# A change to a kernel

A Trainium2 kernel in Tile. Each change is traced through the code before it is run; then its result is given, and at the end why.

## The inputs

From the reference program:

~~~python
D_MODEL = 1024
BATCH = 1
SEQ = 512
DEPTH = 1
DEC_BATCH = 8
DEC_SEQ = 8
PAST_LEN = 4096
PAGE_SIZE = 128
N_HEADS_A = 8
HEAD_DK = 128
HEAD_DV = 128
D_QK = N_HEADS_A * HEAD_DK
D_VA = N_HEADS_A * HEAD_DV
D_CONV = 2 * D_QK + D_VA
CONV_W = 4
DELTA_CHUNK = 64
MLP_CHUNK = 128
N_GROUPS_B = 8
D_B = 1024
GROUP_DIM_B = D_B // N_GROUPS_B
D_FF = ((8 * D_MODEL // 3 + 255) // 256) * 256
SPLIT_POINTS = (D_CONV,
                D_CONV + D_VA,
                D_CONV + D_VA + N_HEADS_A,
                D_CONV + D_VA + 2 * N_HEADS_A,
                D_CONV + D_VA + 2 * N_HEADS_A + 2 * D_B)
D_IN = D_CONV + D_VA + 2 * N_HEADS_A + 2 * D_B + 2 * D_MODEL
kernel_name = "hybrid_gdn_chunkmlp_decoder_step"
_drawn_inputs = setup_inputs
def setup_inputs(seed: int = 0) -> dict:
    key = jax.random.key(seed)
    ks = jax.random.split(key, 24)
    f32 = jnp.float32
    def nrm(k, shape, scale):
        return jax.random.normal(k, shape, f32) * scale
    def gain(k, shape):
        return 1.0 + 0.05 * jax.random.normal(k, shape, f32)
    dt = jax.random.uniform(ks[8], (DEPTH, N_HEADS_A), f32, 0.001, 0.1)
    return {
        "x_prompt": nrm(ks[0], (BATCH, SEQ, D_MODEL), 1.0),
        "x_sample": nrm(ks[1], (DEC_BATCH, DEC_SEQ, D_MODEL), 1.0),
        "state_delta": nrm(ks[2], (DEPTH, DEC_BATCH, N_HEADS_A, HEAD_DK, HEAD_DV), 0.1),
        "state_conv": nrm(ks[3], (DEPTH, DEC_BATCH, CONV_W - 1, D_CONV), 1.0),
        "norm_pre_mix": gain(ks[4], (DEPTH, D_MODEL)),
        "w_in": nrm(ks[5], (DEPTH, D_MODEL, D_IN), D_MODEL ** -0.5),
        "conv_w": nrm(ks[6], (DEPTH, CONV_W, D_CONV), CONV_W ** -0.5),
        "a_log": jnp.log(jax.random.uniform(ks[7], (DEPTH, N_HEADS_A), f32, 1.0, 16.0)),
        "dt_bias": jnp.log(jnp.expm1(dt)),
        "delta_norm_w": gain(ks[9], (DEPTH, HEAD_DV)),
        "sgu_ln_w": gain(ks[10], (DEPTH, D_B)),
        "sgu_ln_b": nrm(ks[11], (DEPTH, D_B), 0.02),
        "w_spatial": nrm(ks[12], (DEPTH, N_GROUPS_B, MLP_CHUNK, MLP_CHUNK), MLP_CHUNK ** -0.5),
        "b_spatial": 1.0 + 0.1 * jax.random.normal(ks[13], (DEPTH, N_GROUPS_B, MLP_CHUNK), f32),
        "w_proj_a": nrm(ks[14], (DEPTH, D_VA, D_MODEL), D_VA ** -0.5),
        "w_proj_b": nrm(ks[15], (DEPTH, D_B, D_MODEL), D_B ** -0.5),
        "w_out": nrm(ks[16], (DEPTH, D_MODEL, D_MODEL), D_MODEL ** -0.5),
        "norm_post_mix": gain(ks[17], (DEPTH, D_MODEL)),
        "norm_pre_ffn": gain(ks[18], (DEPTH, D_MODEL)),
        "w_ffn_in": nrm(ks[19], (DEPTH, D_MODEL, 2 * D_FF), D_MODEL ** -0.5),
        "w_ffn_out": nrm(ks[20], (DEPTH, D_FF, D_MODEL), D_FF ** -0.5),
        "norm_post_ffn": gain(ks[21], (DEPTH, D_MODEL)),
    }
def setup_inputs(seed=0):
    import zlib
    import numpy as np
    out = dict(_drawn_inputs(seed))
    spreads = {}
    factors = {'sgu_ln_b': 2.835}
    for name, (base, spread) in spreads.items():
        noise = np.random.default_rng([zlib.crc32(name.encode()), seed]).standard_normal(out[name].shape)
        drawn = base * np.exp(spread * noise) if base else spread * noise
        out[name] = __import__('jax').numpy.asarray(drawn.astype(out[name].dtype))
    for name, factor in factors.items():
        out[name] = (out[name] * factor).astype(out[name].dtype)
    return out
~~~

## The kernel

This version passes the check below. Parts that the changes do not touch are left out, as marked.

~~~python
from contextlib import ExitStack
import concourse.bass as bass
import concourse.tile as tile
from concourse import mybir
F32 = mybir.dt.float32
F32R = mybir.dt.float32r
BF16 = mybir.dt.bfloat16
AF = mybir.ActivationFunctionType
ALU = mybir.AluOpType
P = 128
D = 1024
KT = 8
NS = 64
NP = 512
T = NS + NP
HALF = T // 2
H = 8
DFF = 2816
FT = DFF // P
NB = 32
EPS = 1e-6
C_Q, C_K, C_V, C_Z, C_AB, C_U, C_VM, C_GA, C_GB = 0, 1024, 2048, 3072, 4096, 4112, 5136, 6160, 7184
CONSTS = ["ident", "ones", "triu", "mneg", "triu_s", "ones_s", "mneg_s", "tril_s", "seqm", "seqm4"]
# ... lines 24 to 51 left out
HOST_CONSTS, CONST_OFF = _host_consts()
def tcol(t):
    return (0, NS) if t == 0 else (NS + P * (t - 1), P)
def build(tc, I, O):
    with ExitStack() as ctx:
        _build(ctx, tc, I, O)
def _build(ctx, tc, I, O):
    nc = tc.nc
    V, S, G, TE = nc.vector, nc.scalar, nc.gpsimd, nc.tensor
    ld = nc.sync.dma_start
    st = nc.gpsimd.dma_start
    x_p, x_s = I["x_prompt"][0], I["x_sample"].rearrange("s t d -> (s t) d")
    w_in = I["w_in"][0]
    def pool(name, bufs, **kw):
        return tc.tile_pool(name=name, bufs=bufs, **kw)
# ... lines 67 to 73 left out
    def mmt():
        return mm.tile([P, 512], F32, name="mmps", tag="mmps")
    def bank():
        return pg.tile([P, 512], F32, name="bank", tag="bank")
    def ev(w=T):
        return evp.tile([P, 603], F32, name="ev", tag="ev")[:, :w]
    def tt(out, a, b, op):
        V.tensor_tensor(out=out, in0=a, in1=b, op=op)
    def stt(out, a, s, b, op0, op1):
        V.scalar_tensor_tensor(out=out, in0=a, scalar=s, in1=b, op0=op0, op1=op1)
    def ts(out, a, s1, op0, s2=None, op1=None):
        if op1 is None:
            V.tensor_scalar(out=out, in0=a, scalar1=s1, scalar2=None, op0=op0)
        else:
            V.tensor_scalar(out=out, in0=a, scalar1=s1, scalar2=s2, op0=op0, op1=op1)
    def act(out, a, f, scale=1.0, accum=None):
        S.activation(out=out, in_=a, func=f, scale=scale, accum_out=accum)
    def rsqrt(out, a, eps, tmp, root=None):
        ts(a, a, eps, ALU.add)
        act(out, a, AF.Sqrt)
        V.reciprocal(out=out, in_=out)
        tt(tmp, out, out, ALU.mult)
        tt(tmp, tmp, a, ALU.mult)
        ts(tmp, tmp, -0.5, ALU.mult, 1.5, ALU.add)
        tt(out, out, tmp, ALU.mult)
        if root is not None:
            tt(root, out, a, ALU.mult)
    con = cst.tile([P, HOST_CONSTS.shape[1]], F32, name="con")
    def c(n):
        o, (r, w) = CONST_OFF[n]
        return con[:r, o:o + w]
    ident = c("ident")
# ... lines 106 to 108 left out
    for t in range(5):
        _, n = tcol(t)
        xt0[t] = p0.tile([P, D], F32, name=f"xt{t}", tag="xt")
        ld(out=xt0[t][:n], in_=x_s if t == 0 else x_p[(t - 1) * P:t * P])
        if t == 0:
            ld(out=con, in_=I["consts"])
    NROW = 121
    feat = p0.tile([P, P], F32, name="feat", bufs=1)
# ... lines 117 to 120 left out
    ps = bank()
    TE.transpose(ps[:, 0:113], feat[0:113], ident[0:113, 0:113])
    fcol = cst.tile([P, 113], F32, name="fcol")
    V.tensor_copy(fcol, ps[:, 0:113])
    def convc(tap, tile_i):
        return fcol[:, tap * 24 + tile_i:tap * 24 + tile_i + 1]
    def npm(k):
        return fcol[:, 96 + k:97 + k]
    def npf(k):
        return fcol[:, 104 + k:105 + k]
    dnw = fcol[:, 112:113]
    dtb = cst.tile([P, 2, H], F32, name="dtb")
    st(out=dtb[:, 0], in_=I["dt_bias"][0].partition_broadcast(P))
    st(out=dtb[:, 1], in_=I["a_log"][0].partition_broadcast(P))
    def norm_tile(src, n, junk, sm):
        src = src if isinstance(src, list) else [src]
        w = D // len(src)
        ss = sm.tile([P, 5], F32, name="ss", tag="ss")
        for q, a in enumerate(src):
            act(junk[:n, q * w:(q + 1) * w], a[:n], AF.Square, scale=1.0 / 32.0, accum=ss[:n, 3 * q:3 * q + 1])
        if len(src) == 2:
            tt(ss[:n, 0:1], ss[:n, 0:1], ss[:n, 3:4], ALU.add)
        rsqrt(ss[:n, 1:2], ss[:n, 0:1], EPS, ss[:n, 2:3])
        return ss[:, 1:2]
    def split_fm(src, t, hi, lo, wcol):
        o, n = tcol(t)
        for q in range(2):
            ps = bank()
            for j in range(4):
                k = 4 * q + j
                TE.transpose(ps[:, j * P:j * P + n], src[:n, k * P:(k + 1) * P], ident[:n, :n])
            for j in range(4):
                k = 4 * q + j
                act(hi[k][:, o:o + n], ps[:, j * P:j * P + n], AF.Copy, scale=wcol(k))
                stt(lo[k][:, o:o + n], ps[:, j * P:j * P + n], wcol(k), hi[k][:, o:o + n], ALU.mult, ALU.subtract)
    def fm_tiles(p, nm, tag, n=KT):
        hi = [p.tile([P, T], F32R, name=f"{nm}h{k}", tag=tag) for k in range(n)]
        lo = [p.tile([P, T], F32R, name=f"{nm}l{k}", tag=tag) for k in range(n)]
        return hi, lo
    xh, xl = fm_tiles(xk, "x", "xk")
    for t in range(5):
        _, n = tcol(t)
        junk = p0.tile([P, D], F32, name="junk", tag="junk", bufs=1)
        r = norm_tile(xt0[t], n, junk, p0)
        xs = p0.tile([P, D], F32, name="xs", tag="xs", bufs=2)
# ... lines 166 to 168 left out
    def wsplit(raw, hi, lo):
        S.copy(out=hi, in_=raw)
        tt(lo, raw, hi, ALU.subtract)
    def wunit(w, col, k0, nk):
        raw = wp.tile([P, KT, P], F32, name="wraw", tag="wraw", bufs=2)
        ld(out=raw[:, :nk], in_=w[k0 * P:(k0 + nk) * P, col:col + P].rearrange("(k p) m -> p k m", p=P))
        hi = wp.tile([P, KT, P], F32R, name="whi", tag="whi")
        lo = wp.tile([P, KT, P], F32R, name="wlo", tag="wlo")
        wsplit(raw[:, :nk], hi[:, :nk], lo[:, :nk])
        return hi, lo
    def fm(w, col, hi, lo, evac, nk=KT):
        def part(ps, hf, wh, wl, k0, n):
            for j in range(n):
                k = k0 + j
                for i, (a, b) in enumerate(((wh, hi), (wh, lo), (wl, hi))):
                    TE.matmul(ps[:, :HALF], lhsT=a[:, j, :], rhs=b[k][:, hf * HALF:(hf + 1) * HALF],
                              start=(k == 0 and i == 0), stop=(k == nk - 1 and i == 2))
        pss = [mmt(), mmt()]
        for k0 in range(0, nk, KT):
            n = min(KT, nk - k0)
            wh, wl = wunit(w, col, k0, n)
            for hf in range(2):
                part(pss[hf], hf, wh, wl, k0, n)
                if k0 + n == nk:
                    evac(hf, pss[hf], slice(hf * HALF, (hf + 1) * HALF))
    def split(src, hi, lo):
        S.copy(out=hi, in_=src)
        tt(lo, src, hi, ALU.subtract)
    gbd = dr.tile([KT, P, T], F32, name="gbd")
    gad = dr.tile([KT, P, T], F32, name="gad")
    pgd = dr.tile([KT, P, T], F32, name="pgd")
    def gate(col, dst, m):
        sg = ev()
        fm(w_in, col + m * P, xh, xl, lambda hf, ps, sl: act(sg[:, sl], ps[:, :HALF], AF.Sigmoid))
        st(out=dst[m], in_=sg)
    NGB = 4
    for m in range(NGB):
# ... lines 206 to 208 left out
    vtm = gv.tile([P, 5, D], F32, name="vtm")
    wst = gv.tile([P, 8, P], F32, name="wst")
    wbt = gv.tile([NS, 8, NS], F32, name="wbt")
    bsp = gv.tile([P, 8, P], F32, name="bsp")
    st(out=bsp.rearrange("p g i -> p (g i)"),
       in_=I["b_spatial"].rearrange("l g i -> l (g i)")[0].partition_broadcast(P))
    ab = cst.tile([P, 5, 16], F32, name="ab")
    NV = 1040
    CH = ((0, 346), (346, 694), (694, 1040))
    pw = ExitStack()
    wv = pw.enter_context(pool("wv", 1))
    lnw = wv.tile([P, 2, D], F32, name="lnw")
# ... lines 221 to 223 left out
    for k in range(KT):
        raw = wv.tile([P, NV], F32, name="vraw", tag="vraw", bufs=2)
        ld(out=raw[:, 0:D], in_=w_in[k * P:(k + 1) * P, C_VM:C_VM + D])
        ld(out=raw[:, D:NV], in_=w_in[k * P:(k + 1) * P, C_AB:C_AB + 16])
        hi = wv.tile([P, NV], F32R, name=f"vh{k}")
        lo = wv.tile([P, NV], F32R, name=f"vl{k}")
# ... lines 230 to 232 left out
    for t in range(5):
# ... lines 234 to 246 left out
        bs = wv.tile([P, 2, 6], F32, name="bs", tag="bs", bufs=2)
        mv = wv.tile([P, 4], F32, name="mv", tag="mv", bufs=2)
        for q in range(2):
            V.bn_stats(out=bs[:n, q], in_=vt[:, q * 512:(q + 1) * 512])
        V.bn_aggr(out=mv[:n, 0:2], in_=bs[:n])
# ... lines 252 to 259 left out
    wsn = wv.tile([P, 8, P], F32, name="wsn")
    st(out=wsn, in_=I["w_spatial"][0].rearrange("g i j -> i g j"))
    wbn = wv.tile([NS, 8, 8], F32, name="wbn")
    for s in range(8):
        st(out=wbn[s * 8:(s + 1) * 8], in_=I["w_spatial"][0, :, 0:8, 0:8].rearrange("g i j -> i g j"))
    wbe = wv.tile([NS, 8, NS], F32, name="wbe")
# ... lines 266 to 269 left out
        ps = bank()
# ... lines 271 to 274 left out
    ps = bank()
# ... lines 276 to 281 left out
    def okt(nm, dt=F32):
        return ok.tile([P, T], dt, name=nm, tag="ok")
    gat = cst.tile([P, 12, 5, H], F32, name="gat")
    X, E1, Z, Z2, GL, BETA, GC, EGN, EKD, SSK, SSQ, SSO = (gat[:, i] for i in range(12))
    a_, b_ = ab[:, :, 0:H], ab[:, :, H:16]
    def bc5(x):
        return x.unsqueeze(1).broadcast_to([P, 5, H])
    tt(X, a_, bc5(dtb[:, 0]), ALU.add)
    stt(E1, X, -1.0, X, ALU.mult, ALU.max)
    act(E1, E1, AF.Exp, scale=-1.0)
    ts(Z, E1, 2.0, ALU.add)
    V.reciprocal(out=Z, in_=Z)
# ... lines 294 to 304 left out
    act(BETA, b_, AF.Exp, scale=-1.0)
    ts(BETA, BETA, 1.0, ALU.add)
    V.reciprocal(out=BETA, in_=BETA)
    G.memset(gat[:, 6:12], 1.0)
    gm_s = cst.tile([NS, 8, H], F32, name="gm_s")
    tt(gm_s, GL[:NS, 0].unsqueeze(1).broadcast_to([NS, 8, H]), c("seqm").unsqueeze(2).broadcast_to([NS, 8, H]),
       ALU.mult)
    ps = bank()
# ... lines 313 to 324 left out
    EGL = cst.tile([P, 4, H], F32, name="egl")
    EGS = cst.tile([P, 8, H], F32, name="egs")
# ... lines 327 to 332 left out
    ps = bank()
# ... lines 334 to 336 left out
    gcd = dr.tile([H, T], F32, name="gcd")
# ... lines 338 to 340 left out
    obh, obl = [], []
    for g in range(8):
        ug = ev()
        fm(w_in, C_U + g * P, xh, xl, lambda hf, ps, sl: act(ug[:, sl], ps[:, :HALF], AF.Gelu))
        pm = bank()
        for cc in range(4):
            TE.matmul(pm[:, cc * P:(cc + 1) * P], lhsT=vtm[:, 1 + cc, g * P:(g + 1) * P], rhs=wst[:, g],
                      start=True, stop=True)
        pss = bank()
        TE.matmul(pss[:, :NS], lhsT=vtm[:NS, 0, g * P:(g + 1) * P], rhs=wbt[:, g], start=True, stop=True)
# ... lines 351 to 361 left out
    for m in range(KT):
        sg = ev()
        if m < NGB:
            ld(out=sg, in_=gbd[m])
        def evac(hf, ps, sl):
            if m < NGB:
                tt(sg[:, sl], ps[:, :HALF], sg[:, sl], ALU.mult)
            else:
                S.copy(out=sg[:, sl], in_=ps[:, :HALF])
        fm(I["w_proj_b"][0], m * P, obh, obl, evac)
        st(out=pgd[m], in_=sg)
    gd = ExitStack()
    dp = gd.enter_context(pool("dp", 1))
    HG = 4
    def dt_(shape, nm, bufs=1, dt=F32):
        return dp.tile(shape, dt, name=nm, tag=nm, bufs=bufs)
# ... lines 378 to 381 left out
        ps = bank()
# ... lines 383 to 385 left out
    NM = 4 * HG
    XT = dt_([P, NM, P], "XT")
    XS = dt_([NS, HG, NS], "XS")
    XH = dt_([P, NM, NS], "XH")
    ZT = dt_([P, 8 * 136], "ZT")
    PRE = [dt_([P, 611], f"pre{i}") for i in range(2)]
    for z in [XT, XS, XH, ZT] + [p_[:, 0:3] for p_ in PRE]:
        G.memset(z, 0.0)
    oF = [None] * H
    def v4(a):
        return a.rearrange("p (a b) -> p a b", b=P)
    def ck(cc):
        return slice(NS + cc * P, NS + (cc + 1) * P)
    def jk():
        return dt_([P, P], "jk", 2, BF16)
    def qkv(h0, F, part, hh):
        ti = part * 8 + h0 + hh
        pre = PRE[ti % 2]
        sv = pre[:, 515:603].rearrange("p (s e) -> p s e", e=11)
        V.tensor_copy(sv[:, :, 0:3], sct[:, ti].rearrange("p (s e) -> p s e", e=3))
        psc = []
        def evac(hf, ps, sl):
            if hf == 0:
                S.copy(out=sv[:, :, 3:11], in_=ps[:, :NS].rearrange("p (s e) -> p s e", e=8))
                S.copy(out=pre[:, 3:227], in_=ps[:, NS:HALF])
            else:
                S.copy(out=pre[:, 227:515], in_=ps[:, :HALF])
                psc.append(ps[:27, 320:448])
        fm(w_in, ti * P, xh, xl, evac)
        psc = psc[0]
        lv = dt_([P, 27], "lv", 1)
        V.tensor_copy(lv.rearrange("p (q e) -> p q e", e=3),
                      pre[:, 512:611].rearrange("p (q e) -> p q e", e=11)[:, :, 0:3])
        TE.transpose(psc, lv, ident)
        acc = ev(603)
        act(acc[:, 0:600], pre[:, 0:600], AF.Copy, scale=convc(0, ti))
        for tap in range(1, 4):
            stt(acc[:, 0:600], pre[:, tap:tap + 600], convc(tap, ti), acc[:, 0:600], ALU.mult, ALU.add)
        f = okt(f"f{part}_{h0 + hh}")
        act(f[:, NS:], acc[:, 0:512], AF.Silu)
        act(f[:, :NS].rearrange("p (s e) -> p s e", e=8),
            acc[:, 515:603].rearrange("p (s e) -> p s e", e=11)[:, :, 0:8], AF.Silu)
        F[part, hh] = f
        csn = dt_([27, P], "csn", 1)
        V.tensor_copy(csn, psc)
        f0 = part * D + (h0 + hh) * P
        st(out=O["sc_p"][0, 0][:, f0:f0 + P], in_=csn[0:3])
        st(out=O["sc_s"][0].rearrange("s r f -> (s r) f")[:, f0:f0 + P], in_=csn[3:27])
    class Delta:
        pass
    def delta(h0):
        F = {}
        hs = range(HG)
        sel = lambda a: a[:, :, h0:h0 + HG]
        Kd, Vp, an = {}, {}, {}
        L = Delta()
        def key_tiles():
            return [lambda hh=hh: qkv(h0, F, 1, hh) for hh in hs]
        def alloc():
            L.Kds = dt_([NS, HG, P], "Kds")
            L.sm = sm = dt_([P, 13, 5, HG], "sm", 1)
            L.smf = sm.rearrange("p a t h -> p a (t h)")
            L.IRK, L.FQ = sm[:, 6], sm[:, 7]
            L.CC, L.SCL, L.TMP, L.TM2 = (sm[:, i] for i in (8, 9, 10, 11))
            L.at = dt_([P, NM, P], "at")
            L.ats = dt_([NS, HG, NS], "rq")
            L.vo = dt_([P, HG, P], "vo")
            L.Vps, L.oS = L.vo[:NS], L.vo[NS:P]
            L.ans = dt_([NS, HG, NS], "ans")
        def decay(hh):
            h = h0 + hh
            gcr = ev()
            st(out=gcr, in_=gcd[h].partition_broadcast(P))
            de = ev()
            stt(de[:NS, :NS], gcr[:NS, :NS], GC[:NS, 0, h:h + 1], c("mneg_s"), ALU.subtract, ALU.min)
            for cc in range(4):
                stt(de[:, ck(cc)], gcr[:, ck(cc)], GC[:, 1 + cc, h:h + 1], c("mneg"), ALU.subtract, ALU.min)
            act(de[:NS, :NS], de[:NS, :NS], AF.Exp)
            act(de[:, NS:], de[:, NS:], AF.Exp)
            return gcr, de
        def prep_k(hh):
            h = h0 + hh
            ps = bank()
            TE.transpose(ps[:NS, 0:P], F[1, hh][:, :NS], ident)
            act(jk()[:NS], ps[:NS, 0:P], AF.Square, accum=SSK[:NS, 0, h:h + 1])
            ts(L.Kds[:, hh], ps[:NS, 0:P], EKD[:NS, 0, h:h + 1], ALU.mult)
            tp = bank()
            for cc in range(4):
                TE.transpose(tp[:, cc * P:(cc + 1) * P], F[1, hh][:, ck(cc)], ident)
            for cc in range(4):
                act(jk(), tp[:, cc * P:(cc + 1) * P], AF.Square, accum=SSK[:, 1 + cc, h:h + 1])
            Kd[hh] = dt_([P, 4, P], "Kd", HG)
            tt(Kd[hh], v4(tp), EKD[:, 1:5, h:h + 1].broadcast_to([P, 4, P]), ALU.mult)
        def norm_k():
            V.tensor_copy(L.sm[:, 0], sel(SSK))
            rsqrt(L.smf[:, 2], L.smf[:, 0], EPS, L.smf[:, 4], L.smf[:, 6])
            tt(L.CC, L.sm[:, 2], L.sm[:, 2], ALU.mult)
            tt(L.CC, L.CC, sel(BETA), ALU.mult)
        def gram(hh):
            _, de = decay(hh)
            pgs = bank()
            TE.matmul(pgs[:NS, 0:NS], lhsT=F[1, hh][:, :NS], rhs=F[1, hh][:, :NS], start=True, stop=True)
            stt(L.ats[:, hh], pgs[:NS, 0:NS], L.CC[:NS, 0, hh:hh + 1], de[:NS, :NS], ALU.mult, ALU.mult)
            pk = bank()
            for cc in range(4):
                TE.matmul(pk[:, cc * P:(cc + 1) * P], lhsT=F[1, hh][:, ck(cc)], rhs=F[1, hh][:, ck(cc)],
                          start=True, stop=True)
            for cc in range(4):
                stt(L.at[:, hh * 4 + cc], pk[:, cc * P:(cc + 1) * P], L.CC[:, 1 + cc, hh:hh + 1], de[:, ck(cc)],
                    ALU.mult, ALU.mult)
        def invert():
            at, ats = L.at, L.ats
            NE = NM * 4 + 2 * HG
            d1 = dr.tile([NE, NB, NB], F32, name=f"d1_{h0}")
            d2 = dr.tile([2, NE, NB, NB], F32, name=f"d2_{h0}")
# ... lines 501 to 562 left out
            for q in range(0, NM, 8):
                pp = bank().rearrange("p (m c) -> p m c", c=NS)
                for m in range(8):
                    TE.matmul(pp[0:64, m], lhsT=p2[64:P, q + m], rhs=XT[64:P, q + m, 64:P], start=True, stop=True)
                ts(XT[0:64, q:q + 8, 64:P], pp[0:64], -1.0, ALU.mult)
            yield
        def val(hh):
            qkv(h0, F, 2, hh)
            ps = bank()
            TE.transpose(ps[:NS, 0:P], F[2, hh][:, :NS], ident)
            ts(L.Vps[:, hh], ps[:NS, 0:P], L.IRK[:NS, 0, hh:hh + 1], ALU.mult)
            tv = bank()
            for cc in range(4):
                TE.transpose(tv[:, cc * P:(cc + 1) * P], F[2, hh][:, ck(cc)], ident)
            Vp[hh] = dt_([P, 4, P], "Vp", HG)
            tt(Vp[hh], v4(tv), L.IRK[:, 1:5, hh:hh + 1].broadcast_to([P, 4, P]), ALU.mult)
        def query(hh):
            h = h0 + hh
            qkv(h0, F, 0, hh)
            gcr, de = decay(hh)
            sq = bank()
            TE.matmul(sq[NS:P, 0:P], lhsT=F[0, hh][:, :NS], rhs=ident, start=True, stop=True)
            TE.matmul(sq[:NS, P:P + NS], lhsT=F[1, hh][:, :NS], rhs=F[0, hh][:, :NS], start=True, stop=True)
            act(jk()[NS:P], sq[NS:P, 0:P], AF.Square, accum=SSQ[NS:P, 0, h:h + 1])
            tt(L.ans[:, hh], sq[:NS, P:P + NS], de[:NS, :NS], ALU.mult)
            tq = bank()
            for cc in range(4):
                TE.transpose(tq[:, cc * P:(cc + 1) * P], F[0, hh][:, ck(cc)], ident)
            for cc in range(4):
                act(jk(), tq[:, cc * P:(cc + 1) * P], AF.Square, accum=SSQ[:, 1 + cc, h:h + 1])
            pq = bank()
            for cc in range(4):
                TE.matmul(pq[:, cc * P:(cc + 1) * P], lhsT=F[1, hh][:, ck(cc)], rhs=F[0, hh][:, ck(cc)],
                          start=True, stop=True)
            an[hh] = dt_([P, NP], "an", HG)
            tt(an[hh], pq, de[:, NS:], ALU.mult)
            act(gcr, gcr, AF.Exp)
            tt(F[0, hh], F[0, hh], gcr, ALU.mult)
        def norm_q():
            V.tensor_copy(L.sm[:, 1], sel(SSQ))
            rsqrt(L.smf[:, 3], L.smf[:, 1], EPS, L.smf[:, 5])
            ts(L.FQ, L.sm[:, 3], P ** -0.5, ALU.mult)
        zv = ZT.rearrange("p (s c) -> p s c", c=136)
        def sample(q):
            pr = (2 * q, 2 * q + 1)
            Vps, oS, CC = L.Vps, L.oS, L.CC
            Si = {}
            px = bank()
            for i, hh in enumerate(pr):
                Si[i] = dt_([P, 8, P], "Si", 2)
                ld(out=Si[i], in_=I["state_delta"][0, :, h0 + hh].rearrange("s k v -> k s v"))
                for o_, f in ((0, F[1, hh]), (NS, F[0, hh])):
                    V.tensor_copy(zv[:, :, o_:o_ + 8], f[:, :NS].rearrange("p (s e) -> p s e", e=8))
                for s in range(8):
                    TE.matmul(px[:, i * P:(i + 1) * P], lhsT=ZT[:, s * P:(s + 1) * P], rhs=Si[i][:, s],
                              start=(s == 0), stop=(s == 7))
            yield
            rq = dt_([P, 2, P], "rq", 1)
            for i, hh in enumerate(pr):
                stt(rq[:NS, i], px[:NS, i * P:(i + 1) * P], EGN[:NS, 0, h0 + hh:h0 + hh + 1], Vps[:, hh],
                    ALU.mult, ALU.add)
            S.copy(out=rq[NS:P], in_=px[NS:P, 0:256].rearrange("p (a b) -> p a b", b=P))
            for i, hh in enumerate(pr):
                TE.matmul(px[:NS, 256 + i * P:256 + (i + 1) * P], lhsT=XS[:, hh], rhs=rq[:NS, i], start=True, stop=True)
            w2 = dt_([NS, 2, P], "w2s", 1)
            tt(w2, px[:NS, 256:512].rearrange("p (a b) -> p a b", b=P),
               CC[:NS, 0, pr[0]:pr[0] + 2].unsqueeze(2).broadcast_to([NS, 2, P]), ALU.mult)
            for i, hh in enumerate(pr):
                TE.matmul(px[NS:P, i * P:(i + 1) * P], lhsT=L.ans[:, hh], rhs=w2[:, i], start=True, stop=True)
            yield
            tt(oS[:, pr[0]:pr[0] + 2], px[NS:P, 0:256].rearrange("p (a b) -> p a b", b=P), rq[NS:P], ALU.add)
            for i, hh in enumerate(pr):
                h = h0 + hh
                act(jk()[NS:P], oS[:, hh], AF.Square, accum=SSO[NS:P, 0, h:h + 1])
                we = dt_([NS, 4, P], "xe")
                tt(we, w2[:, i].unsqueeze(1).broadcast_to([NS, 4, P]), c("seqm4").unsqueeze(2).broadcast_to([NS, 4, P]),
                   ALU.mult)
                for z in range(2):
                    ps = bank()
                    rows = slice(32 * z, 32 * z + 32)
                    TE.matmul(ps, lhsT=L.Kds[rows, hh], rhs=we[rows].rearrange("p s v -> p (s v)"), start=True, stop=True)
                    for s in range(4):
                        sq = 4 * z + s
                        stt(Si[i][:, sq], Si[i][:, sq], EGS[:, sq, h:h + 1], ps[:, s * P:(s + 1) * P], ALU.mult, ALU.add)
                st(out=O["sd_s"][0, :, h].rearrange("s k v -> k s v"), in_=Si[i])
                yield
        def scan():
            CC = L.CC
            L.oR = oR = dt_([P, HG, 4, P], "at")
            St = {q: dt_([P, 2, P], "St", 2) for q in range(2)}
            for cc in range(4):
                for q in range(2):
                    pr = (2 * q, 2 * q + 1)
                    S0 = St[q]
                    pA = bank()
                    Rw = {}
                    if cc == 0:
                        for i, hh in enumerate(pr):
                            Rw[i] = Vp[hh][:, 0]
                    else:
                        for i, hh in enumerate(pr):
                            TE.matmul(pA[:, i * P:(i + 1) * P], lhsT=F[1, hh][:, ck(cc)], rhs=S0[:, i],
                                      start=True, stop=True)
                        R = dt_([P, 2, P], "R", 2)
                        for i, hh in enumerate(pr):
                            stt(R[:, i], pA[:, i * P:(i + 1) * P], EGN[:, 1 + cc, h0 + hh:h0 + hh + 1], Vp[hh][:, cc],
                                ALU.mult, ALU.add)
                            Rw[i] = R[:, i]
                    for i, hh in enumerate(pr):
                        TE.matmul(pA[:, 256 + i * P:256 + (i + 1) * P], lhsT=XT[:, hh * 4 + cc], rhs=Rw[i],
                                  start=True, stop=True)
                    w2 = dt_([P, 2, P], "w2", 2)
                    for i, hh in enumerate(pr):
                        act(w2[:, i], pA[:, 256 + i * P:256 + (i + 1) * P], AF.Copy, scale=CC[:, 1 + cc, hh:hh + 1])
                    pB = bank()
                    for i, hh in enumerate(pr):
                        TE.matmul(pB[:, i * P:(i + 1) * P], lhsT=Kd[hh][:, cc], rhs=w2[:, i], start=True, stop=True)
                    pO = pA
                    for i, hh in enumerate(pr):
                        o_ = pO[:, i * P:(i + 1) * P]
                        if cc:
                            TE.matmul(o_, lhsT=F[0, hh][:, ck(cc)], rhs=S0[:, i], start=True, stop=False)
                        TE.matmul(o_, lhsT=an[hh][:, cc * P:(cc + 1) * P], rhs=w2[:, i], start=(cc == 0), stop=True)
                    if cc == 0:
                        V.tensor_copy(S0.rearrange("p a b -> p (a b)"), pB[:, 0:256])
                    else:
                        for i, hh in enumerate(pr):
                            stt(S0[:, i], S0[:, i], EGL[:, cc, h0 + hh:h0 + hh + 1], pB[:, i * P:(i + 1) * P],
                                ALU.mult, ALU.add)
                    for i, hh in enumerate(pr):
                        act(jk(), pO[:, i * P:(i + 1) * P], AF.Square, accum=SSO[:, 1 + cc, h0 + hh:h0 + hh + 1])
                        S.copy(out=oR[:, hh, cc], in_=pO[:, i * P:(i + 1) * P])
                    yield
                if cc % 2 == 0:
                    yield from sample(cc // 2)
            for q in range(2):
                st(out=O["sd_p"][0, 0, h0 + 2 * q:h0 + 2 * q + 2].rearrange("h k v -> k h v"), in_=St[q])
        def output():
            oR, oS, TMP, SCL, FQ = L.oR, L.oS, L.TMP, L.SCL, L.FQ
            tt(TMP, FQ, FQ, ALU.mult)
            tt(TMP, TMP, sel(SSO), ALU.mult)
            ts(TMP, TMP, 1.0 / P, ALU.mult)
            rsqrt(SCL, TMP, EPS, L.TM2)
            tt(SCL, SCL, FQ, ALU.mult)
            tt(oS, oS, SCL[NS:P, 0].unsqueeze(2).broadcast_to([NS, HG, P]), ALU.mult)
            for hh in hs:
                oF[h0 + hh] = okt(f"oF{h0 + hh}")
            ps = bank()
            for hh in hs:
                TE.transpose(ps[:, hh * NS:(hh + 1) * NS], oS[:, hh], ident[NS:P, NS:P])
            for hh in hs:
                act(oF[h0 + hh][:, :NS], ps[:, hh * NS:(hh + 1) * NS], AF.Copy, scale=dnw)
            for hh in hs:
                tt(oR[:, hh], oR[:, hh], SCL[:, 1:5, hh:hh + 1].broadcast_to([P, 4, P]), ALU.mult)
                ps = bank()
                for cc in range(4):
                    TE.transpose(ps[:, cc * P:(cc + 1) * P], oR[:, hh, cc], ident)
                act(oF[h0 + hh][:, NS:], ps, AF.Copy, scale=dnw)
# ... lines 721 to 725 left out
    def ztile(h):
        sg = ev()
        def evac(hf, ps, sl):
            act(sg[:, sl], ps[:, :HALF], AF.Silu)
            tt(sg[:, sl], sg[:, sl], oF[h][:, sl], ALU.mult)
        fm(w_in, C_Z + h * P, xh, xl, evac)
        oah[h], oal[h] = okt(f"oah{h}", F32R), okt(f"oal{h}", F32R)
        split(sg, oah[h], oal[h])
    def gate_b_late(m):
        pbt = ev()
        ld(out=pbt, in_=pgd[m])
        sg = ev()
        def evac(hf, ps, sl):
            act(sg[:, sl], ps[:, :HALF], AF.Sigmoid)
            tt(sg[:, sl], sg[:, sl], pbt[:, sl], ALU.mult)
        fm(w_in, C_GB + m * P, xh, xl, evac)
        st(out=pgd[m], in_=sg)
    def weave(gen, tiles, steps):
        n, done = len(tiles), 0
        for i, _ in enumerate(gen):
            while done < n and done * steps < (i + 1) * n:
                tiles[done]()
                done += 1
        for t_ in tiles[done:]:
            t_()
    dA, dB = delta(0), delta(4)
    ga = [lambda m=m: gate(C_GA, gad, m) for m in range(KT)]
    gb = [lambda m=m: gate_b_late(m) for m in range(NGB, KT)]
    zt = [lambda h=h: ztile(h) for h in range(H)]
    def keys(d):
        d.alloc()
        for hh in range(HG):
            d.prep_k(hh)
        d.norm_k()
        for hh in range(HG):
            d.gram(hh)
    def fill(d):
        return [lambda hh=hh: d.val(hh) for hh in range(HG)] + [lambda hh=hh: d.query(hh) for hh in range(HG)]
    def chain(*gens):
        for g in gens:
            yield from g
    def stage(f):
        f()
        yield
    for t_ in dA.key_tiles():
        t_()
    keys(dA)
    weave(dA.invert(), fill(dA) + [dA.norm_q] + gb[:4], 12)
    weave(chain(dA.scan(), stage(dA.output), stage(lambda: keys(dB))), ga[:1] + dB.key_tiles() + ga[1:4], 18)
    weave(dB.invert(), fill(dB) + [dB.norm_q] + ga[4:], 12)
    weave(chain(dB.scan(), stage(dB.output)), zt[:4], 17)
    for t_ in zt[4:]:
        t_()
    gd.close()
    mh, ml = fm_tiles(xk, "m", "xk")
    for m in range(KT):
        ga, pb_ = ev(), ev()
        ld(out=ga, in_=gad[m])
        ld(out=pb_, in_=pgd[m])
        def evac(hf, ps, sl):
            tt(ga[:, sl], ps[:, :HALF], ga[:, sl], ALU.mult)
            tt(ga[:, sl], ga[:, sl], pb_[:, sl], ALU.add)
            split(ga[:, sl], mh[m][:, sl], ml[m][:, sl])
        fm(I["w_proj_a"][0], m * P, oah, oal, evac)
    x1p = ctx.enter_context(pool("x1p", 1, side="right"))
    x1 = x1p.tile([P, 5, D], F32, name="x1")
    wo = ExitStack()
    wop = wo.enter_context(pool("wop", 1, side="right"))
    npx = wop.tile([P, D], F32, name="npx")
    st(out=npx, in_=I["norm_post_mix"][0].partition_broadcast(P))
    woh, wol = [], []
    for k in range(KT):
        raw = wp.tile([P, KT, P], F32, name="wraw", tag="wraw", bufs=2).rearrange("p k m -> p (k m)")
        ld(out=raw, in_=I["w_out"][0, k * P:(k + 1) * P])
        if k < KT - 1:
            hi = wop.tile([P, D], F32R, name=f"oh{k}")
            lo = wop.tile([P, D], F32R, name=f"ol{k}")
        else:
            hi = wp.tile([P, KT, P], F32R, name="whi", tag="whi").rearrange("p k m -> p (k m)")
            lo = wp.tile([P, KT, P], F32R, name="wlo", tag="wlo").rearrange("p k m -> p (k m)")
        wsplit(raw, hi, lo)
        woh.append(hi)
        wol.append(lo)
    hh_, hl_ = fm_tiles(ok, "h", "ok")
    for t in range(5):
        o, n = tcol(t)
        xt = wop.tile([P, D], F32, name="xr", tag="xr", bufs=2)
        ld(out=xt[:n], in_=x_s if t == 0 else x_p[(t - 1) * P:t * P])
        ps = (mmt(), bank())
        for k in range(KT):
            for i, (a, b) in enumerate(((mh, woh), (mh, wol), (ml, woh))):
                for q in range(2):
                    TE.matmul(ps[q], lhsT=a[k][:, o:o + P], rhs=b[k][:, q * 512:(q + 1) * 512],
                              start=(k == 0 and i == 0), stop=(k == KT - 1 and i == 2))
        r = norm_tile([p_[:, :] for p_ in ps], n, x1[:, t], wop)
        for q in range(2):
            qs = slice(q * 512, (q + 1) * 512)
            stt(x1[:n, t, qs], ps[q][:n], r[:n], npx[:n, qs], ALU.mult, ALU.mult)
        tt(x1[:n, t], x1[:n, t], xt[:n], ALU.add)
        r = norm_tile(x1[:, t], n, xt, wop)
        ts(xt[:n], x1[:n, t], r[:n], ALU.mult)
        split_fm(xt, t, hh_, hl_, npf)
    wo.close()
    fp = ctx.enter_context(pool("fp", 2, side="right"))
    ah = [(xk if k < 16 else fp).tile([P, T], F32R, name=f"ah{k}", tag="xk" if k < 16 else f"ah{k}",
                                      bufs=16 if k < 16 else 1) for k in range(FT)]
    al = [fp.tile([P, T], F32R, name=f"al{k}", tag=f"al{k}", bufs=1) for k in range(FT)]
    wfi = I["w_ffn_in"][0]
    for m in range(FT):
        sg = ev()
        fm(wfi, m * P, hh_, hl_, lambda hf, ps, sl: act(sg[:, sl], ps[:, :HALF], AF.Silu))
        def evac(hf, ps, sl):
            tt(sg[:, sl], ps[:, :HALF], sg[:, sl], ALU.mult)
            split(sg[:, sl], ah[m][:, sl], al[m][:, sl])
        fm(wfi, DFF + m * P, hh_, hl_, evac)
    okc.close()
    gt = ctx.enter_context(pool("gt", 2))
    ytm = gt.tile([P, 5, D], F32, name="ytm", bufs=1)
    nfx = gt.tile([P, D], F32, name="nfx", bufs=1)
    st(out=nfx, in_=I["norm_post_ffn"][0].partition_broadcast(P))
    ssy = gt.tile([P, 5, 8], F32, name="ssy", bufs=1)
    G.memset(ssy, 1.0)
    for m in range(KT):
        yf = ev()
        fm(I["w_ffn_out"][0], m * P, ah, al, lambda hf, ps, sl: act(yf[:, sl], ps[:, :HALF], AF.Copy), nk=FT)
        pt = bank()
        for cc in range(4):
            TE.transpose(pt[:, cc * P:(cc + 1) * P], yf[:, NS + cc * P:NS + (cc + 1) * P], ident)
        for cc in range(4):
            act(ev()[:, :P], pt[:, cc * P:(cc + 1) * P], AF.Square, scale=1.0 / 32.0,
# ... lines 856 to 863 left out
    ry = gt.tile([P, 5], F32, name="ry", bufs=1)
    rs_ = gt.tile([P, 2, 5], F32, name="rs_", bufs=1)
    V.tensor_reduce(out=rs_[:, 0], in_=ssy, axis=mybir.AxisListType.X, op=ALU.add)
    rsqrt(ry, rs_[:, 0], EPS, rs_[:, 1])
    for t in range(5):
        _, n = tcol(t)
        stt(x1[:n, t], ytm[:n, t], ry[:n, t:t + 1], x1[:n, t], ALU.mult, ALU.add)
        out = O["y_s"].rearrange("s t d -> (s t) d") if t == 0 else O["y_p"][0, (t - 1) * P:t * P]
        ld(out=out, in_=x1[:n, t])
_INS = ["x_prompt", "x_sample", "state_delta", "state_conv", "norm_pre_mix", "w_in", "conv_w", "a_log", "dt_bias",
        "delta_norm_w", "sgu_ln_w", "sgu_ln_b", "w_spatial", "b_spatial", "w_proj_a", "w_proj_b", "w_out",
        "norm_post_mix", "norm_pre_ffn", "w_ffn_in", "w_ffn_out", "norm_post_ffn"]
_OUTS = {"y_p": (1, 512, 1024), "y_s": (8, 8, 1024), "sd_p": (1, 1, 8, 128, 128), "sc_p": (1, 1, 3, 3072),
         "cv_p": (1, 1, 128, 1024), "sd_s": (1, 8, 8, 128, 128), "sc_s": (1, 8, 3, 3072), "cv_s": (1, 8, 8, 1024)}
def kernel(**inputs):
# ... lines 879 to 882 left out
    arrays, I, O = {}, {}, {}
# ... lines 884 to 886 left out
    for name, a in arrays.items():
        I[name] = nc.dram_tensor(name, a.shape, mybir.dt.from_np(a.dtype), kind="ExternalInput").ap()
    for name, shape in _OUTS.items():
        O[name] = nc.dram_tensor("out_" + name, shape, F32, kind="ExternalOutput").ap()
# ... lines 891 to 894 left out
TCKW = {"schedule_with_timeline_sim": True}
~~~

## The check

Each version is built for the chip and then run in the instruction-level simulator with its race detector on. The run must end, and the outputs must be finite and agree with the reference within bounds. A version can fail by a data race, a semaphore race, a deadlock, NaN or inf, wrong values, a read of memory that it has not written, or a refusal by the build. The simulator fills memory that was never written with NaN and refuses most reads of bytes that still belong to an earlier tile. Tile gives a tile its slot at its first write; tiles of one tag take their slots in the order in which the code first writes them, while other ready work may be reordered; a deadlock over slots is found when the kernel is built.

## Change 1, to the kernel above

~~~diff
--- before.py
+++ after.py
@@ -440,7 +440,7 @@
         Kd, Vp, an = {}, {}, {}
         L = Delta()
         def key_tiles():
-            return [lambda hh=hh: qkv(h0, F, 1, hh) for hh in hs]
+            return [lambda hh=hh: qkv(h0, F, 1, hh) for hh in hs] + [lambda hh=hh: qkv(h0, F, 0, hh) for hh in hs]
         def alloc():
             L.Kds = dt_([NS, HG, P], "Kds")
             L.sm = sm = dt_([P, 13, 5, HG], "sm", 1)
@@ -476,13 +476,25 @@
                 act(jk(), tp[:, cc * P:(cc + 1) * P], AF.Square, accum=SSK[:, 1 + cc, h:h + 1])
             Kd[hh] = dt_([P, 4, P], "Kd", HG)
             tt(Kd[hh], v4(tp), EKD[:, 1:5, h:h + 1].broadcast_to([P, 4, P]), ALU.mult)
-        def norm_k():
+        def prep_q(hh):
+            h = h0 + hh
+            sq = bank()
+            TE.matmul(sq[NS:P, 0:P], lhsT=F[0, hh][:, :NS], rhs=ident, start=True, stop=True)
+            act(jk()[NS:P], sq[NS:P, 0:P], AF.Square, accum=SSQ[NS:P, 0, h:h + 1])
+            tq = bank()
+            for cc in range(4):
+                TE.transpose(tq[:, cc * P:(cc + 1) * P], F[0, hh][:, ck(cc)], ident)
+            for cc in range(4):
+                act(jk(), tq[:, cc * P:(cc + 1) * P], AF.Square, accum=SSQ[:, 1 + cc, h:h + 1])
+        def norm_qk():
             V.tensor_copy(L.sm[:, 0], sel(SSK))
-            rsqrt(L.smf[:, 2], L.smf[:, 0], EPS, L.smf[:, 4], L.smf[:, 6])
+            V.tensor_copy(L.sm[:, 1], sel(SSQ))
+            rsqrt(L.smf[:, 2:4], L.smf[:, 0:2], EPS, L.smf[:, 4:6], L.smf[:, 6:8])
             tt(L.CC, L.sm[:, 2], L.sm[:, 2], ALU.mult)
             tt(L.CC, L.CC, sel(BETA), ALU.mult)
+            ts(L.FQ, L.sm[:, 3], P ** -0.5, ALU.mult)
         def gram(hh):
-            _, de = decay(hh)
+            gcr, de = decay(hh)
             pgs = bank()
             TE.matmul(pgs[:NS, 0:NS], lhsT=F[1, hh][:, :NS], rhs=F[1, hh][:, :NS], start=True, stop=True)
             stt(L.ats[:, hh], pgs[:NS, 0:NS], L.CC[:NS, 0, hh:hh + 1], de[:NS, :NS], ALU.mult, ALU.mult)
@@ -493,6 +505,16 @@
             for cc in range(4):
                 stt(L.at[:, hh * 4 + cc], pk[:, cc * P:(cc + 1) * P], L.CC[:, 1 + cc, hh:hh + 1], de[:, ck(cc)],
                     ALU.mult, ALU.mult)
+            TE.matmul(pgs[:NS, P:P + NS], lhsT=F[1, hh][:, :NS], rhs=F[0, hh][:, :NS], start=True, stop=True)
+            tt(L.ans[:, hh], pgs[:NS, P:P + NS], de[:NS, :NS], ALU.mult)
+            pq = bank()
+            for cc in range(4):
+                TE.matmul(pq[:, cc * P:(cc + 1) * P], lhsT=F[1, hh][:, ck(cc)], rhs=F[0, hh][:, ck(cc)],
+                          start=True, stop=True)
+            an[hh] = dt_([P, NP], "an", HG)
+            tt(an[hh], pq, de[:, NS:], ALU.mult)
+            act(gcr, gcr, AF.Exp)
+            tt(F[0, hh], F[0, hh], gcr, ALU.mult)
         def invert():
             at, ats = L.at, L.ats
             NE = NM * 4 + 2 * HG
@@ -576,32 +598,6 @@
                 TE.transpose(tv[:, cc * P:(cc + 1) * P], F[2, hh][:, ck(cc)], ident)
             Vp[hh] = dt_([P, 4, P], "Vp", HG)
             tt(Vp[hh], v4(tv), L.IRK[:, 1:5, hh:hh + 1].broadcast_to([P, 4, P]), ALU.mult)
-        def query(hh):
-            h = h0 + hh
-            qkv(h0, F, 0, hh)
-            gcr, de = decay(hh)
-            sq = bank()
-            TE.matmul(sq[NS:P, 0:P], lhsT=F[0, hh][:, :NS], rhs=ident, start=True, stop=True)
-            TE.matmul(sq[:NS, P:P + NS], lhsT=F[1, hh][:, :NS], rhs=F[0, hh][:, :NS], start=True, stop=True)
-            act(jk()[NS:P], sq[NS:P, 0:P], AF.Square, accum=SSQ[NS:P, 0, h:h + 1])
-            tt(L.ans[:, hh], sq[:NS, P:P + NS], de[:NS, :NS], ALU.mult)
-            tq = bank()
-            for cc in range(4):
-                TE.transpose(tq[:, cc * P:(cc + 1) * P], F[0, hh][:, ck(cc)], ident)
-            for cc in range(4):
-                act(jk(), tq[:, cc * P:(cc + 1) * P], AF.Square, accum=SSQ[:, 1 + cc, h:h + 1])
-            pq = bank()
-            for cc in range(4):
-                TE.matmul(pq[:, cc * P:(cc + 1) * P], lhsT=F[1, hh][:, ck(cc)], rhs=F[0, hh][:, ck(cc)],
-                          start=True, stop=True)
-            an[hh] = dt_([P, NP], "an", HG)
-            tt(an[hh], pq, de[:, NS:], ALU.mult)
-            act(gcr, gcr, AF.Exp)
-            tt(F[0, hh], F[0, hh], gcr, ALU.mult)
-        def norm_q():
-            V.tensor_copy(L.sm[:, 1], sel(SSQ))
-            rsqrt(L.smf[:, 3], L.smf[:, 1], EPS, L.smf[:, 5])
-            ts(L.FQ, L.sm[:, 3], P ** -0.5, ALU.mult)
         zv = ZT.rearrange("p (s c) -> p s c", c=136)
         def sample(q):
             pr = (2 * q, 2 * q + 1)
@@ -693,8 +689,6 @@
                         act(jk(), pO[:, i * P:(i + 1) * P], AF.Square, accum=SSO[:, 1 + cc, h0 + hh:h0 + hh + 1])
                         S.copy(out=oR[:, hh, cc], in_=pO[:, i * P:(i + 1) * P])
                     yield
-                if cc % 2 == 0:
-                    yield from sample(cc // 2)
             for q in range(2):
                 st(out=O["sd_p"][0, 0, h0 + 2 * q:h0 + 2 * q + 2].rearrange("h k v -> k h v"), in_=St[q])
         def output():
@@ -706,7 +700,7 @@
             tt(SCL, SCL, FQ, ALU.mult)
             tt(oS, oS, SCL[NS:P, 0].unsqueeze(2).broadcast_to([NS, HG, P]), ALU.mult)
             for hh in hs:
-                oF[h0 + hh] = okt(f"oF{h0 + hh}")
+                oF[h0 + hh] = F[0, hh]
             ps = bank()
             for hh in hs:
                 TE.transpose(ps[:, hh * NS:(hh + 1) * NS], oS[:, hh], ident[NS:P, NS:P])
@@ -756,11 +750,22 @@
         d.alloc()
         for hh in range(HG):
             d.prep_k(hh)
-        d.norm_k()
+            d.prep_q(hh)
+            yield
+        d.norm_qk()
+        yield
         for hh in range(HG):
             d.gram(hh)
+            yield
+    def both(d):
+        a, b = d.scan(), chain(d.sample(0), d.sample(1))
+        for _ in range(10):
+            next(a, None)
+            yield
+            next(b, None)
+            yield
     def fill(d):
-        return [lambda hh=hh: d.val(hh) for hh in range(HG)] + [lambda hh=hh: d.query(hh) for hh in range(HG)]
+        return [lambda hh=hh: d.val(hh) for hh in range(HG)]
     def chain(*gens):
         for g in gens:
             yield from g
@@ -769,11 +774,10 @@
         yield
     for t_ in dA.key_tiles():
         t_()
-    keys(dA)
-    weave(dA.invert(), fill(dA) + [dA.norm_q] + gb[:4], 12)
-    weave(chain(dA.scan(), stage(dA.output), stage(lambda: keys(dB))), ga[:1] + dB.key_tiles() + ga[1:4], 18)
-    weave(dB.invert(), fill(dB) + [dB.norm_q] + ga[4:], 12)
-    weave(chain(dB.scan(), stage(dB.output)), zt[:4], 17)
+    weave(chain(keys(dA), dA.invert()), fill(dA) + gb + ga[:2], 22)
+    weave(chain(both(dA), stage(dA.output), keys(dB)), dB.key_tiles() + ga[2:4], 30)
+    weave(dB.invert(), fill(dB) + ga[4:], 13)
+    weave(chain(both(dB), stage(dB.output)), zt[:4], 22)
     for t_ in zt[4:]:
         t_()
     gd.close()
@@ -807,17 +811,20 @@
         woh.append(hi)
         wol.append(lo)
     hh_, hl_ = fm_tiles(ok, "h", "ok")
-    for t in range(5):
+    def wo_mm(t):
         o, n = tcol(t)
-        xt = wop.tile([P, D], F32, name="xr", tag="xr", bufs=2)
-        ld(out=xt[:n], in_=x_s if t == 0 else x_p[(t - 1) * P:t * P])
         ps = (mmt(), bank())
         for k in range(KT):
             for i, (a, b) in enumerate(((mh, woh), (mh, wol), (ml, woh))):
                 for q in range(2):
                     TE.matmul(ps[q], lhsT=a[k][:, o:o + P], rhs=b[k][:, q * 512:(q + 1) * 512],
                               start=(k == 0 and i == 0), stop=(k == KT - 1 and i == 2))
-        r = norm_tile([p_[:, :] for p_ in ps], n, x1[:, t], wop)
+        return ps
+    def wo_norm(t, ps):
+        o, n = tcol(t)
+        xt = wop.tile([P, D], F32, name="xr", tag="xr", bufs=2)
+        ld(out=xt[:n], in_=x_s if t == 0 else x_p[(t - 1) * P:t * P])
+        r = norm_tile(list(ps), n, x1[:, t], wop)
         for q in range(2):
             qs = slice(q * 512, (q + 1) * 512)
             stt(x1[:n, t, qs], ps[q][:n], r[:n], npx[:n, qs], ALU.mult, ALU.mult)
@@ -825,6 +832,11 @@
         r = norm_tile(x1[:, t], n, xt, wop)
         ts(xt[:n], x1[:n, t], r[:n], ALU.mult)
         split_fm(xt, t, hh_, hl_, npf)
+    prev = wo_mm(0)
+    for t in range(5):
+        cur = wo_mm(t + 1) if t < 4 else None
+        wo_norm(t, prev)
+        prev = cur
     wo.close()
     fp = ctx.enter_context(pool("fp", 2, side="right"))
     ah = [(xk if k < 16 else fp).tile([P, T], F32R, name=f"ah{k}", tag="xk" if k < 16 else f"ah{k}",
~~~

### Trace

1. The diff, hunk by hunk.
 - `key_tiles` returns 8 closures: four `qkv` of part 1, then four of part 0 (tag `ok`).
 - `prep_q` is new (two `bank()` tiles, `jk`, SSQ). `norm_k` becomes `norm_qk`, which covers `smf` rows 0:2 to 6:8 and FQ.
 - `gram` gains the k·q products, `ans`, `an`, the exponential of `gcr`, and the scaling of `F[0, hh]`.
 - `query` and `norm_q` go.
 - `scan` no longer yields from `sample`.
 - `output` sets `oF[h0 + hh] = F[0, hh]` in place of a new `ok` tile.
 - `keys` becomes a generator. `both` is new, `fill` is only the four `val`, and the four weaves are rewritten.
 - The output projection splits into `wo_mm` and `wo_norm`, with one tile of lookahead (tags `mmps`, `bank`, `xr`).

2. `key_tiles`, the `ok` tag. The bufs line is left out; `fm_tiles(ok, "h", "ok")` needs 16 tiles together, so at least 16 slots exist.
 - A takes F1 and F0 (8) and val tiles F2 (12). B's eight key and query tiles then make 20.
 - Is there room? `val` is the only reader of F2, which it transposes into `Vp` and `Vps`, so four slots return early. A F1, A F0, B F1 and B F0 are 16.
 - B's F2 then takes A's F1 slots, whose readers in `scan` and `sample` come earlier in code.
 - For `zt[:4]`, `oah`/`oal` 0 and 1 take B's F2 slots. Tiles 2 and 3 take those of oF0 to oF3, and oF3's last read, in `evac`, precedes the first write of `oal[3]`. With 16 slots this fits exactly.

3. `prep_q` and `norm_qk` operands. `sq[NS:P, 0:P]` is written by a matmul into PSUM and read by ScalarE, as the removed `query` did.
 - `sel(SSQ)` copies all partitions of column 0, yet `prep_q` fills only NS:P there. Rows 0:NS hold the 1.0 of `G.memset(gat[:, 6:12], 1.0)`, because SSQ is index 10.
 - `rsqrt` writes root to `smf[:, 6:8]`: row 6 is IRK and row 7 is FQ, which `ts(L.FQ, L.sm[:, 3], ...)` then overwrites. The values come out as before.

4. `gram`. `pgs[:NS, 0:NS]` finishes its group (`start=True, stop=True`) before the second group starts at columns 128 to 191.
 - Does the second start spoil the first sum? The Trainium skill states that the first matmul's flag clears has-written bits, not data, over the bank. The first group is complete, so only its data matter.
 - The VectorE read of columns 0:64 and the second TensorE write share a bank. Tile tracks both on one tile and orders them.
 - `F[0, hh]` is scaled only after `pq`, the sample product and `prep_q` have read it unscaled. `L.ans`, `an` and `gcr` are written before later reads.

5. `scan`, `sample`, `both`. `scan` yields 4 × 2 = 8 times, and its ninth `next` issues the `sd_p` stores. Each `sample` yields 1 + 1 + 2 = 4 times, so the chain yields 8 and ends on its ninth.
 - Ten trips exhaust both, and `both` itself yields 20 times.
 - `L.oS` and `oR` are therefore complete before `stage(d.output)`, and `oF = F[0, hh]` is overwritten only after its readers.
 - Tag `at` runs A's `at`, `oR`, then B's `at` in code order. Tag `rq` runs `ats`, the two sample tiles, then B's `ats`.
 - `d.sample`, `d.prep_q` and `d.norm_qk` must be attributes of `L`. The lines that attach them (721 to 725) are left out and not judged.

6. Second weave: 20 + 1 + 9 = 30 steps, n = 10 tiles. Is a B tile used before its `qkv`?
 - After i = 20 the test `done * 30 < 210` has run tiles 0 to 6: four keys and queries 0 to 2.
 - At i = 21, `keys(dB)` does `prep_k(0)` and `prep_q(0)`, whose inputs exist, and the eighth tile follows. `prep_q(3)` comes at i = 24. This order holds.

7. First weave: `weave(chain(keys(dA), dA.invert()), fill(dA) + gb + ga[:2], 22)`. `gb` holds m = 4 to 7, so n = 4 + 4 + 2 = 10, and tiles 0 to 3 are `val(0)` to `val(3)`. The generator is stepped before each test `done * 22 < (i + 1) * 10`.
 - i = 0: `keys` runs `alloc`, `prep_k(0)`, `prep_q(0)` and yields. The test 0 < 10 is true, so `val(0)` is emitted. Then 22 < 10 is false.
 - i = 1: `prep_k(1)`, `prep_q(1)`; 22 < 20 is false.
 - i = 2: `prep_k(2)`, `prep_q(2)`; 22 < 30 is true, so `val(1)` is emitted.
 - i = 3: the fourth pair; 44 < 40 is false.
 - i = 4: `norm_qk` runs; 44 < 50 is true, so `val(2)` is emitted.

8. What does `val(0)` read at i = 0? `ts(L.Vps[:, hh], ps[:NS, 0:P], L.IRK[:NS, 0, hh:hh + 1], ALU.mult)`, and later `tt(Vp[hh], v4(tv), L.IRK[:, 1:5, hh:hh + 1]..., ALU.mult)`.
 - `L.IRK` is `sm[:, 6]`. Does any earlier line write that row? `alloc` only calls `dt_` for `sm`, with no memset. `prep_k` and `prep_q` write SSK and SSQ, which live in `gat`, plus `Kds`, `Kd` and `jk`.
 - The first writer of any byte of `sm` is `V.tensor_copy(L.sm[:, 0], sel(SSK))` inside `norm_qk`, and the first writer of row 6 is its `rsqrt` root. Both are emitted at i = 4.
 - `val(0)` and `val(1)` thus come before them in the traced order, and Tile derives dependencies from that order. The later write can only be placed behind the read, so no scheduling turns it into the producer.
 - In the old code `keys(dA)` ran to its end before the weave, so the row was filled.

9. Does the same fault occur for B? The second weave ends only after all of `keys(dB)`, so `val` of B, in the third weave, follows `norm_qk`. Only heads 0 and 1 of A are hit.

10. Output projection. `prev = wo_mm(0)`; each trip issues `wo_mm(t + 1)` and then `wo_norm(t, prev)`, and the last trip gives `cur = None`.
 - Two live `mmps` slots suffice, as `fm` already uses two.
 - Two `bank` tiles are held while `split_fm` wants more; the previous pair is released after the two `stt` reads, which do not depend on it. The `bank` count is left out.
 - `a[k][:, o:o + P]` at t = 0 spans columns 0 to 127 and at t = 4 spans 448 to 575, inside T = 576.

11. Weighing. The slot counts, PSUM sharing and generator lengths hold on the printed lines. The `IRK` read in step 8 is certain on every schedule and comes earliest: `sm` has no write, hence no slot contents of its own, when `val(0)` reads it. That should be refused as a read of unwritten or foreign bytes. The forecast is a failing read of never-written memory.

Verdict before the run: it reads memory that it has not written, or goes out of bounds (chance of passing: 4 in 100).

### Result

The version read memory that it had not written, or went out of bounds.

~~~text
RuntimeError: Attempt to read data for sbuf tensor sm_2933 (id: 265) accessed memory that's potentially conflicting with
  - vl6_613 (line 229, 
~~~

## Trying a fix

Step 8 found this. `sm_2933` (id 265) is A's `sm`, read for `L.IRK` by the early `val` calls. The message's `vl6_613`, line 229, is `lo` of `wv`, an earlier tile on overlapping bytes. The rest of the message is cut.

~~~diff
--- before.py
+++ after.py
@@ -775,5 +775,5 @@
     for t_ in dA.key_tiles():
         t_()
-    weave(chain(keys(dA), dA.invert()), fill(dA) + gb + ga[:2], 22)
+    weave(chain(keys(dA), dA.invert()), gb[:2] + fill(dA) + gb[2:] + ga[:2], 22)
     weave(chain(both(dA), stage(dA.output), keys(dB)), dB.key_tiles() + ga[2:4], 30)
     weave(dB.invert(), fill(dB) + ga[4:], 13)
~~~

Two `gate_b_late` tiles now go out at i = 0 and i = 2. `val(0)` follows at i = 4, after that step has run `norm_qk`, and `val(1)` to `val(3)` come at i = 6, 8 and 11. The gates need neither `sm` nor head tiles, and the ten tiles are unchanged. The B keys still finish before `val`. The remaining risk is a second fault in `both` or the output lookahead, through left-out bank counts. Chance of passing: 87 in 100.

The patched version passed the check.

The pass confirms that `val` emitted behind `norm_qk` clears the refusal; the patched version was not run on a chip. The patch cures the fault and keeps all ten filler tiles. It gives up only the placing of `val(0)` and `val(1)` among the `prep_k`/`prep_q` steps. Draining `keys(dA)` before the weave would also mend the order, but none of its steps would then be interleaved with the filler in the code.

## Why change 1 failed

The deciding rule is the check's refusal to read bytes that still belong to an earlier tile. Before the change, `keys(dA)` was a plain call that ran to its end ahead of the weave, which protected the row. By the code a chip would also be harmed, since `Vps` and `Vp` of those two heads would be scaled by stale bytes (not run).

The trace in hindsight. The forecast was right, and by the real cause. Steps 7 and 8 decided it, and the patched version bears them out: only the places of two gate tiles and the four `val` tiles in the first weave changed.

Steps 2, 5 and 10 rested partly on left-out lines: the `ok` bufs, the attributes attached to `L`, and the `bank` count. The patched version leaves `both`, `oF[h0 + hh] = F[0, hh]` and the projection lookahead as change 1 wrote them, so its pass shows that they work together in the simulator, though no run tested one of them alone. Step 9 also holds: B's `val` runs after all of `keys(dB)`, and the third weave needed no edit.

To carry over. When a setup function becomes a generator woven with filler tiles, run the weave's counter from its first trip and check that every filler's inputs, including small scalar rows such as `IRK`, are already written when it is emitted.
